# A change to a kernel

A Trainium2 kernel in raw Bass. Each change is traced through the code before it is run; then its result is given, and at the end why.

## The inputs

From the reference program:

~~~python
D_MODEL = 1024
BATCH = 1
SEQ = 256
DEPTH = 2
SGU_CHUNK = 128
SGU_GROUPS = 4
SGU_WIDTH = 512
SGU_GROUP_W = SGU_WIDTH // SGU_GROUPS
SSM_WIDTH = 512
SSM_GROUP = 16
SSM_GROUPS = SSM_WIDTH // SSM_GROUP
SSM_STATE = 64
DT_MIN = 0.001
DT_MAX = 0.1
ATT_HEADS = 8
HEAD_DIM = 64
ATT_WIDTH = ATT_HEADS * HEAD_DIM
MOBA_BLOCK = 256
MOBA_TOPK = 3
Q_CHUNK = 128
N_BRANCH = 3
IN_COLS = 2 * SGU_WIDTH + SSM_WIDTH + 3 * ATT_WIDTH + N_BRANCH * D_MODEL
D_FF = -(-8 * D_MODEL // (3 * 256)) * 256
DN_ALPHA = (2 * DEPTH) ** 0.25
DN_BETA = (8 * DEPTH) ** -0.25
LN_EPS = 1e-5
NEG_INF = -1e30
DEPTH_2 = 1
CTX_LEN = 256
GRID_W = 64
H_M = 8
D_HM = 64
W_M = H_M * D_HM
H_R = 8
D_HR = 64
W_R = H_R * D_HR
MIX_W = W_M + W_R
W_LORA = 64
A_LORA = 64
G_LORA = 128
CONV_K = 3
CONV_CH = 2 * W_M + 3 * W_R
SECTION_WIDTHS = (W_M, W_M, W_R, W_R, W_R, W_M, W_M, 4 * H_M, W_LORA, W_LORA, A_LORA, G_LORA)
IN_COLS_2 = sum(SECTION_WIDTHS)
CHUNK = 64
N_GROUPS = 4
E_PER_GROUP = 8
def setup_inputs(seed=0):
    out = dict(first_inputs(seed))
    for name, value in second_inputs(seed + 1).items():
        if name != "x":
            out[name + "_2"] = value
    return out
def setup_inputs(seed=0):
    import zlib
    import numpy as np
    out = dict(_drawn_inputs(seed))
    spreads = {}
    factors = {'sgu_ln_g': 5.478,
     'sgu_ln_b': 7.02,
     'sgu_b': 4.491,
     'ssm_lambda_re': 64.0,
     'ssm_lambda_im': 28.896,
     'ssm_log_dt': 27.24,
     'ssm_b_re': 37.44,
     'ssm_b_im': 35.856,
     'ssm_c_re': 23.56,
     'ssm_c_im': 30.296,
     'glu_b': 25.149,
     'm_bias_i_2': 3.523,
     'm_norm_w_2': 3.095,
     'r_kk_2': 35.754,
     'r_ka_2': 3.331,
     'r_norm_w_2': 3.056,
     'r_norm_b_2': 14.485,
     'ln2_b_2': 2.823,
     'rt_g_b_2': 4.578,
     'rt_e_b_2': 12.711}
    for name, (base, spread) in spreads.items():
        noise = np.random.default_rng([zlib.crc32(name.encode()), seed]).standard_normal(out[name].shape)
        drawn = base * np.exp(spread * noise) if base else spread * noise
        out[name] = jnp.asarray(drawn.astype(out[name].dtype))
    for name, factor in factors.items():
        out[name] = (out[name] * factor).astype(out[name].dtype)
    return out
~~~

## The kernel

This version passes the check below. Parts that the changes do not touch are left out, as marked.

~~~python
import math
from contextlib import ExitStack
import numpy as np
import concourse.bass as bass
from concourse import mybir
ALU = mybir.AluOpType
ACT = mybir.ActivationFunctionType
AX_X = mybir.AxisListType.X
F32 = mybir.dt.float32
P = 128
D = 1024
DC = D // P
# ... lines 13 to 21 left out
HD = 64
# ... lines 23 to 31 left out
SLOT = 4096
# ... lines 33 to 36 left out
DMAS = {"w13": 2, "pair_in": 2, "one_in": 2}
PAIR_SLOTS = 4
# ... lines 39 to 46 left out
    keys = [("xT", 0), ("xT", 1), ("v", 0), ("xT", 2), ("xT", 3), ("v", 1)] + [("ssm", i) for i in range(2)]
# ... lines 48 to 88 left out
        self.at, base = {}, [0] * n
# ... lines 90 to 102 left out
    def value(self, key, it, ago=0):
# ... lines 104 to 107 left out
    def __init__(self, sem, base=0, it=0, per=0):
        self.sem, self.base, self.it, self.per, self.n = sem, base, it, per, 0
    def count(self):
        self.n += 1
        return self.it * self.per + (self.base + self.n)
# ... lines 113 to 115 left out
class Kit:
    def __init__(self, nc, ctx, phases, events):
# ... lines 118 to 121 left out
        pairs = [ph for ph in phases if ph.name in ("first", "pairs")]
        self.ring = Tickets(ring, lambda ph: ph.units, SLOTS)
        self.landings = Tickets(ring, lambda ph: ph.units, SLOTS, lambda ph, key: DMAS.get(key[0], 1))
        own = Tickets(pairs, lambda ph: ph.units, PAIR_SLOTS)
        self.ring.at |= {key: (SLOTS + b, first, per) for key, (b, first, per) in own.at.items()}
        own = Tickets(pairs, lambda ph: ph.units, PAIR_SLOTS, lambda ph, key: DMAS.get(key[0], 1))
        self.landings.at |= {key: (SLOTS + b, first, per) for key, (b, first, per) in own.at.items()}
        sem = lambda name: ctx.enter_context(nc.semaphore(name))
# ... lines 130 to 135 left out
        self.sem = {name: sem(name) for name in events}
        self.psum = ctx.enter_context(nc.psum_tensor("psum", [P, BANKS, BANK], F32))
        self.slot = ctx.enter_context(nc.sbuf_tensor("ring", [P, SLOTS, SLOT], F32))
    def bank(self, key):
        return self.psum[:, self.banks.at[key][0], :]
    def full(self, key):
        return self.used_up(self.closes[key]) if key in self.closes else self.bank_filled[self.banks.at[key][0]]
    def full_count(self, key, it=0, ago=0):
        if key in self.closes:
            return self.ring.value(self.closes[key], it, ago)[1] + 1
        return self.fills.value(key, it, ago)[1]
    def empty(self, key):
        return self.bank_drained[self.banks.at[key][0]]
    def empty_count(self, key, it=0):
        return self.banks.value(key, it)[1]
    def drained_count(self, key, it=0, ago=0):
        return self.banks.value(key, it, ago)[1] + 1
    def used_up(self, key):
        return self.slot_used[self.ring.at[key][0]]
    def free_count(self, key, it=0):
# ... lines 156 to 158 left out
    def landed_count(self, key, it=0):
# ... lines 160 to 165 left out
    def count(self, name, it=0, n=None):
        unit = 16 if name.startswith("dma_") else 1
        n = self.per[name] if n is None else n
        return it * (self.per[name] * unit) + n * unit
# ... lines 170 to 175 left out
def layer_sync(sp, K, A):
    with sp.Fori(0, DEPTH) as l:
        one = bass.ds(l, 1)
        def par(dst, src, name="dma_params"):
            sp.dma_start(dst, src).then_inc(K.sem[name], 16)
        rows = lambda a: a[one].rearrange("a (k p) n -> p (a k) n", p=P)
        src = {"glu_w": A["glu_w"], "w_a": A["w_branch_a"], "w_b": A["w_branch_b"], "w_c": A["w_branch_c"]}
# ... lines 183 to 239 left out
def layer_tensor(pe, K):
# ... lines 241 to 243 left out
    pairs = cols(T)
    with pe.Fori(0, DEPTH) as l:
# ... lines 246 to 287 left out
        bank = K.bank(("vec", 0))
# ... lines 289 to 292 left out
        bank = K.bank(("wT", 0))
# ... lines 294 to 357 left out
        def attend_scores(h):
# ... lines 359 to 365 left out
            two = [(K.bank(("sc", h + i)), slice(i * HD, i * HD + HD)) for i in range(2)]
# ... lines 367 to 462 left out
        for key in banks:
# ... lines 464 to 487 left out
def layer_scalar(act, K):
    with act.Fori(0, DEPTH) as l:
        def drain(key, dst, fn=ACT.Copy, src=lambda bank: bank, **kw):
            act.wait_ge(K.full(key), K.full_count(key, l))
            act.activation(dst, src(K.bank(key)), fn, **kw).then_inc(K.empty(key), 1)
        pairs = lambda bank: bank.rearrange("p (k n) -> p k n", k=2)
# ... lines 494 to 529 left out
        K.link_act = Chain(K.act_done, 0, l, ACT_LINKS)
# ... lines 531 to 584 left out
        link = Chain(K.pool_done, 0, l, POOL_LINKS)
# ... lines 586 to 634 left out
def layer_vector(dve, K):
    with dve.Fori(0, DEPTH) as l:
        link = Chain(K.dve_done, 0, l, 0)
        link.per = K.dve_links
        V, sv = K.vec, K.sv
        tt_op, ts_op = dve.tensor_tensor, dve.tensor_scalar
# ... lines 641 to 707 left out
        def stats(src, mv, st, n):
# ... lines 709 to 711 left out
            dve.sem_inc(link.sem, 1)
            link.count()
            dve.bn_aggr(mv, st[:, 0:n, :].rearrange("p a b -> p (a b)")).then_inc(link.sem, 1)
# ... lines 715 to 760 left out
        for n in range(HEADS):
# ... lines 762 to 774 left out
            ts_op(K.negmax[:, b, :], K.negmax[:, b, :], -HD ** -0.5, None, ALU.mult).then_inc(K.sem["neg_max"], 1)
# ... lines 776 to 787 left out
        pairs = lambda bank: bank.rearrange("p (k n) -> p k n", k=2)
        def gated(x, i):
# ... lines 790 to 794 left out
            tt_op(out, g, pairs(K.bank(("br", x, i))), ALU.mult).then_inc(K.empty(("br", x, i)), 1)
# ... lines 796 to 836 left out
        for c in range(FFN_UNITS):
            dve.wait_ge(K.empty(("f1", c)), K.drained_count(("f1", c), l))
            dve.wait_ge(K.full(("f3", c)), K.full_count(("f3", c), l))
            tt_op(K.hT[:, 2 * c:2 * c + 2, :], pairs(K.silu[:, c % 2, :]), pairs(K.bank(("f3", c))), ALU.mult).then_inc(K.empty(("f3", c)), 1)
# ... lines 841 to 844 left out
HH = 8
ZS = 2
Z0 = 32
CH = 64
HP = HH // 2
# ... lines 850 to 866 left out
def mid_groups():
    keys = [("bvec", 0)]
# ... lines 869 to 873 left out
    keys += [("rv", c) for c in range(4)] + [("rr", i) for i in range(2)] + [("mk", c) for c in range(4)]
    keys += [("ss", 0), ("ss", 1)] + [("mq", i) for i in range(2)]
    keys += [("mv", i) for i in range(SB)] + [("ss", 2), ("ss", 3)] + [("bs", i) for i in range(2)] + [("mo2", i) for i in range(2)]
    keys += [("gT", 0)]
# ... lines 878 to 884 stand in the diff
    closes = {("mod_row", i): ("ada", i) for i in range(4)} | {("late_row", i): ("ada", c) for i, c in enumerate(LATE)}
    closes |= {("lg", 0): ("w2in", 7)}
    return closes | {("rk", 3): ("w2in", 3), ("rv", 3): ("w2in", 4), ("rr", 1): ("w2in", 2), ("mk", 3): ("w2in", 1),
                     ("mq", 1): ("w2in", 0), ("mv", 3): ("w2in", 5), ("mo2", 1): ("w2in", 6)}
# ... lines 889 to 896 stand in the diff
                keys += [("mr", c, z), ("m", c, z), ("nr", c, z)]
# ... lines 898 to 905 stand in the diff
                keys += [("st", c - 1, z)]
        if c == CHUNKS:
# ... lines 908 to 916 stand in the diff
        keys += [("wu", c, z) for z in range(ZS)]
    return keys
# ... lines 919 to 921 left out
    keys = [(k, hp) for k in ("ym", "yv") for hp in range(HP)]
# ... lines 923 to 936 left out
    keys = [("xg1", 0), ("first", 0), ("first", 1), ("in1", 0), ("putT1", 0), ("hidT1", 0), ("down1", 0)]
# ... lines 938 to 941 left out
    keys = [("in", 0), ("xg", 0), ("xg", 1), ("hidT", 0), ("in", 1), ("down", 0), ("hidT", 1), ("putT", 0), ("down", 1)]
# ... lines 943 to 948 left out
MID_EVENTS = dict(
    dma_vec=17, dma_ctx=1, dma_lora=3, silu_c=2, mod=1, nrm_var=2, nrm_std=2, nrm=2, gate_x=1, gate_ln=1, gates_ready=1,
    rk_center=4, rv_center=4, rr_center=4, mk_center=4, mq_center=4, pick=1, gate_w=1, h_m_done=1,
    conv_mk=4, conv_mq=4, kap_sq=4, ss_root=4, kh=4, bonus_in=2, cum=8,
# ... lines 953 to 959 stand in the diff
    planned=1, chosen_at=1,
    x5_var=2, x5_std=2, x5=2,
# ... lines 962 to 1005 left out
def mid_tensor(pe, K):
    ident = K.ident
    def product(out, pairs_, last=None):
        for i, (a, b) in enumerate(pairs_):
            ins = pe.matmul(out, a, b, start=i == 0, stop=i == len(pairs_) - 1)
        if last:
            ins.then_inc(K.full(last), 1)
# ... lines 1013 to 1017 left out
        bank = K.bank(key)
# ... lines 1019 to 1031 left out
    bank = K.bank(("bvec", 0))
# ... lines 1033 to 1064 left out
    bank = K.bank(("lw", 0))
    product(bank, [(w[:, kc, 32:160], K.hsT[:, kc, :]) for kc in range(DC)], ("lw", 0))
    pe.wait_ge(K.empty(("la", 0)), K.empty_count(("la", 0)))
    bank = K.bank(("la", 0))
    product(bank[0:64, :], [(w[:, kc, 160:224], K.hsT[:, kc, :]) for kc in range(DC)], ("la", 0))
    pe.wait_ge(K.empty(("lg", 0)), K.empty_count(("lg", 0)))
    bank = K.bank(("lg", 0))
# ... lines 1072 to 1094 left out
        bank = K.bank(("al", c))
# ... lines 1096 to 1105 left out
        bank = K.bank(("gl", i))
# ... lines 1107 to 1122 left out
    for i in range(SB):
        pe.wait_ge(K.empty(("mv", i)), K.empty_count(("mv", i)))
        bank = K.bank(("mv", i))
# ... lines 1126 to 1130 left out
        bank = K.bank(("bs", i))
# ... lines 1132 to 1134 left out
    def late_row(i):
        strips(K.c_strip_2, ("late_row", i), ("ada", LATE[i]))
    def late_col(i):
        row, key = ("late_row", i), ("late_col", i)
# ... lines 1139 to 1143 left out
    bank = K.bank(("gT", 0))
    n = Z0 + HH
    for i in range(SB):
        ins = pe.transpose(bank[:, i * n:(i + 1) * n], K.g_row[0:n, i * P:(i + 1) * P], ident[0:n, 0:n])
# ... lines 1148 to 1150 left out
    for i in range(SB):
        pe.wait_ge(K.empty(("mv", i)), K.drained_count(("mv", i)))
    for h in range(HH):
        rows, c = slice((h % 2) * HD, (h % 2) * HD + HD), h // 2
        pe.wait_ge(K.empty(("bG", h)), K.empty_count(("bG", h)))
        bank = K.bank(("bG", h))
# ... lines 1157 to 1168 left out
        hp = h // 2
        pe.wait_ge(K.empty(("em", hp)), K.empty_count(("em", hp)))
        bank = K.bank(("em", hp))
# ... lines 1172 to 1175 left out
        ins.then_inc(K.full(("em", hp)), 1)
        late_row(hp)
        pe.wait_ge(K.empty(("num", hp)), K.empty_count(("num", hp)))
        pe.wait_ge(K.empty(("den", hp)), K.empty_count(("den", hp)))
        num, den = K.bank(("num", hp)), K.bank(("den", hp))
# ... lines 1181 to 1195 stand in the diff
    late_col(4)
    for i in (5, 6, 7):
        late_row(i)
# ... lines 1199 to 1202 left out
    for hp in range(HP):
        pe.wait_ge(K.sem[ready], K.count(ready, 0, hp + 1))
        pe.wait_ge(K.empty((mean, hp)), K.empty_count((mean, hp)))
        bank = K.bank((mean, hp))
        pe.matmul(bank[:, 0:T], K.head_mean, src[:, hp, :], start=True, stop=True).then_inc(K.full((mean, hp)), 1)
    for hp in range(HP):
        pe.wait_ge(K.sem[squared], K.count(squared, 0, hp + 1))
        pe.wait_ge(K.empty((var, hp)), K.empty_count((var, hp)))
        bank = K.bank((var, hp))
# ... lines 1212 to 1217 left out
def mid_scalar(act, K):
    link = Chain(K.act_done, K.act_base)
    def drain(key, dst, fn=ACT.Copy, n=BANK, parts=slice(None), src=lambda b: b, **kw):
# ... lines 1221 to 1223 left out
    bank = K.bank(("bvec", 0))
    act.activation(K.vec2, bank[:, 0:P], ACT.Copy)
    act.activation(K.taps, bank[:, P:P + 9 * CONV_CHUNKS].rearrange("p (t c) -> p t c", c=CONV_CHUNKS), ACT.Copy).then_inc(
# ... lines 1227 to 1232 left out
    act.activation(K.c_strip.rearrange("p k (r n) -> p k r n", n=2), K.c_col.unsqueeze(2).broadcast_to([P, DC, STRIP // 2, 2]),
                   ACT.Copy).then_inc(K.sem["silu_c"], 1)
# ... lines 1235 to 1259 left out
        ins = act.activation(K.row_t[r, :], K.row_t[r, :], ACT.Ln, bias=1.0)
# ... lines 1261 to 1264 left out
    def centre(name, i, base, dst, n):
        act.wait_ge(K.full((name, i)), K.full_count((name, i)))
        bank = K.bank((name, i))
        if n == 1:
            act.activation(dst[:, i, :], bank, ACT.Copy, scale=K.taps[:, 4, base + i:base + i + 1]).then_inc(K.sem[name + "_center"], 1)
# ... lines 1270 to 1300 left out
    for i in range(SB):
        drain(("mv", i), K.mv[:, i, :])
# ... lines 1303 to 1305 left out
    def late_row(i):
        drain(("late_row", i), K.ss_root[:, i % 2, :])
    def late_col(i):
        drain(("late_col", i), K.late_raw[:, i, :], n=2 * (BANK // P))
# ... lines 1310 to 1315 left out
    for hp in range(HP):
        for z in range(ZS):
            for hh in range(2):
                h = 2 * hp + hh
                if hp >= 1 and z == hh == 0:
                    act.wait_ge(K.full(("den", hp - 1)), K.full_count(("den", hp - 1)))
# ... lines 1322 to 1327 left out
                if z == 1:
                    act.wait_ge(K.sem["expo"], K.count("expo", 0, turn_m(hp, z, hh)))
                    act.sem_inc(K.empty(("bG", h)), 1)
        if hp >= 1:
            act.wait_ge(K.sem["h_m"], K.count("h_m", 0, hp))
        drain(("em", hp), K.guard, ACT.Exp)
        late_row(hp)
        drain(("den", hp), K.den_abs, ACT.Abs)
# ... lines 1336 to 1345 left out
    for hp in range(HP):
# ... lines 1347 to 1350 left out
    for hp in range(HP):
# ... lines 1352 to 1356 left out
    link = Chain(K.pool_done, K.pool_base)
# ... lines 1358 to 1372 left out
        at = 0 if z == 0 else CH - 1
# ... lines 1374 to 1385 left out
    for hp in range(HP):
# ... lines 1387 to 1393 left out
    K.pool_base = link.base + link.n
def modulation(dve, K, link, m, sums):
    at = VROWS["b_ada"][0] + 24 * m
# ... lines 1397 to 1400 left out
def mid_vector(dve, K):
    link = Chain(K.dve_done, K.dve_base)
    tt_op, ts_op, stt = dve.tensor_tensor, dve.tensor_scalar, dve.scalar_tensor_tensor
# ... lines 1404 to 1442 left out
        ins = dve.tensor_copy(K.gate_w[:, :, Z0 * k:Z0 * k + HH], w[:, :, lo:lo + HH])
    ins.then_inc(K.sem["gate_w"], 1)
    dve.wait_ge(K.full(("lif", 0)), K.full_count(("lif", 0)))
    bank = K.bank(("lif", 0))
# ... lines 1447 to 1449 left out
        ins = ts_op(K.lf_row[r, :], bank[f, :], K.bias_f[f, :], None, ALU.add)
# ... lines 1451 to 1474 left out
        ins = tt_op(K.neg_m[r, :], K.neg_G[r, :], b[r, T:], ALU.subtract)
# ... lines 1476 to 1480 left out
    def conv(name, key, dst, c, base, lat_only):
        dve.wait_ge(K.full(key), K.full_count(key))
        bank = K.bank(key)
# ... lines 1484 to 1487 left out
        last = None
        for dy, dx in conv_taps():
            w = K.taps[:, 3 * (dy + 1) + dx + 1, base + c:base + c + 1]
            for ctx in ((False,) if lat_only or dy else (False, True)):
                if last is not None:
                    last.then_inc(link.sem, 1)
# ... lines 1494 to 1500 left out
                last = stt(out=o, in0=i, scalar=w, in1=o, op0=ALU.mult, op1=ALU.add)
# ... lines 1502 to 1522 left out
    for c in range(4):
        conv("rv", ("rv", c), K.rv, c, 16, False).then_inc(K.empty(("rv", c)), 1)
        dve.wait_ge(K.empty(("rv", c)), K.drained_count(("rv", c)))
    for c in range(4):
        last = conv("rr", ("rr", c // 2), K.r_T, c, 8, True)
        if c % 2 == 0:
            last.then_inc(link.sem, 1)
            dve.wait_ge(link.sem, link.count())
        else:
            last.then_inc(K.empty(("rr", c // 2)), 1)
# ... lines 1533 to 1539 left out
    for c in range(4):
        last = conv("mk", ("mk", c), K.km, c, 4, False)
        last.then_inc(K.empty(("mk", c)), 1)
        dve.wait_ge(K.empty(("mk", c)), K.drained_count(("mk", c)))
    dve.sem_inc(K.sem["conv_mk"], 4)
# ... lines 1545 to 1558 left out
    for c in range(4):
        last = conv("mq", ("mq", c // 2), K.qm, c, 0, True)
        if c % 2 == 0:
            last.then_inc(link.sem, 1)
            dve.wait_ge(link.sem, link.count())
        else:
            last.then_inc(K.empty(("mq", c // 2)), 1)
    dve.wait_ge(K.empty(("mq", 1)), K.drained_count(("mq", 1)))
    dve.sem_inc(K.sem["conv_mq"], 4)
    key_norm(2)
    key_norm(3)
    for i in range(2):
        dve.wait_ge(K.full(("bs", i)), K.full_count(("bs", i)))
        bank = K.bank(("bs", i)).rearrange("p (k n) -> p k n", k=2)
        tt_op(K.bonus[:, 2 * i:2 * i + 2, :], bank, K.rv[:, 2 * i:2 * i + 2, T:], ALU.mult).then_inc(K.empty(("bs", i)), 1)
# ... lines 1574 to 1577 left out
    for hp in range(HP):
        for z in range(ZS):
            for hh in range(2):
                h = 2 * hp + hh
                dve.wait_ge(K.sem["masked"], K.count("masked", 0, turn_m(hp, z, hh)))
# ... lines 1583 to 1589 left out
                if z == 1:
                    dve.wait_ge(K.empty(("qk", h, 0)), K.drained_count(("qk", h, 0)))
                    dve.wait_ge(K.empty(("qk", h, 1)), K.drained_count(("qk", h, 1)))
                    dve.sem_inc(K.sem["weights_m"], 1)
                else:
                    ins.then_inc(K.sem["weights_m"], 1)
        dve.wait_ge(K.empty(("em", hp)), K.drained_count(("em", hp)))
        dve.wait_ge(K.empty(("den", hp)), K.drained_count(("den", hp)))
# ... lines 1598 to 1601 left out
        dve.wait_ge(K.full(("num", hp)), K.full_count(("num", hp)))
        tt_op(K.guard, K.den_abs, K.bank(("num", hp)), ALU.mult).then_inc(K.empty(("num", hp)), 1)
        dve.wait_ge(K.empty(("num", hp)), K.drained_count(("num", hp)))
# ... lines 1605 to 1607 left out
    for hp in range(HP):
        ts_op(K.mixed[:, hp, :], K.hn_c[:, hp, :], col("m_norm_w", hp), None, ALU.mult).then_inc(link.sem, 1)
        dve.wait_ge(link.sem, link.count())
        ins = tt_op(K.mixed[:, hp, :], K.mixed[:, hp, :], K.mixed_gate[:, hp, :], ALU.mult)
# ... lines 1612 to 1616 left out
    K.dve_base = link.base + link.n
def head_norm_vector(dve, K, link, mean, var, centred, src, normed):
    for hp in range(HP):
# ... lines 1620 to 1622 left out
        dve.sem_inc(K.sem[centred], 1)
    for hp in range(HP):
# ... lines 1625 to 1631 left out
def chunk_at(c, z):
    first = (c // LAT) * T
# ... lines 1634 to 1639 stand in the diff
    return bank[:, 0:HP * n * CH].rearrange("p (u n t) -> p u n t", u=HP, n=n)
# ... lines 1641 to 1646 stand in the diff
        for u in range(HP):
            for i, (a, b) in enumerate(terms):
                for r in HEAD_ROWS:
                    ins = pe.matmul(bank[r, u, :], a[r, u], b[r, u], start=i == 0, stop=i == len(terms) - 1)
        ins.then_inc(K.full(key), 1)
    def drained(*keys):
        for key in keys:
            pe.wait_ge(K.empty(key), K.drained_count(key))
# ... lines 1655 to 1686 stand in the diff
            for i, (a, b) in enumerate(((zt_now, z_now), (z_now, zt_now))):
                if i == 0 and n == LEVELS - 1:
                    continue
                for u in range(HP):
                    for r in HEAD_ROWS:
                        ins = pe.matmul(bank[r, u, i, :], a[r, u], b[r, u], start=True, stop=True)
            ins.then_inc(K.full(key), 1)
# ... lines 1694 to 1713 stand in the diff
            each(("gr", c, z), 2, (t.wu[:, :, 0, :], t.own(c, RB, 2)))
        else:
# ... lines 1716 to 1726 stand in the diff
            terms = [(t.own(c, KT), vt), (t.own(c, BT), u0)]
# ... lines 1728 to 1733 stand in the diff
                inner(c, z)
# ... lines 1735 to 1741 stand in the diff
        if c == CHUNKS:
            break
        for n in range(1, LEVELS + 1):
# ... lines 1745 to 1750 stand in the diff
            solved(c, z)
def wkv_scalar(act, K):
# ... lines 1753 to 1759 stand in the diff
        cum = K.cum[:, z, :, at:at + CH]
        one = 1 if z == 0 else 0
        act.activation(t.p[:, c % 2, :, one:one + CH], cum, ACT.Exp, scale=-DECAY_SCALE)
        act.activation(t.p_inv, cum, ACT.Exp, scale=DECAY_SCALE).then_inc(K.sem["decay"], 1)
    def copy(key, dst, src):
        act.wait_ge(K.full(key), K.full_count(key))
        act.activation(dst, src, ACT.Copy).then_inc(K.empty(key), 1)
# ... lines 1767 to 1780 stand in the diff
                for z in range(ZS):
                    key = ("nv", c, z)
                    copy(key, K.wkv[z].own(c, NV), by_pair(K.bank(key), CH))
            if n in (2, 3) and c < CHUNKS - 1:
# ... lines 1785 to 1788 left out
def wkv_vector(dve, K):
    tt_op, stt = dve.tensor_tensor, dve.scalar_tensor_tensor
    spread = lambda a: a.unsqueeze(1).broadcast_to([P, HP, *a.shape[1:]])
    def hats(c, z):
        t, at = K.wkv[z], chunk_at(c, z)
        dve.wait_ge(K.sem["decay"], turn_of(c, z))
        p = t.p[:, c % 2]
        before, upto = (p[:, :, 0:CH], p[:, :, 1:CH + 1]) if z == 0 else (p[:, :, 1:CH + 1], p[:, :, 0:CH])
        kr = t.decayed(c, True)
        tt_op(kr[:, :, 0, :], K.kh[:, :, at:at + CH], before, ALU.mult)
        if c >= LAT:
            tt_op(kr[:, :, 1, :], K.r_T[:, :, at - T:at - T + CH], upto, ALU.mult)
        tt_op(t.kb, K.k_and_a[:, :, :, at:at + CH], t.p_inv.unsqueeze(1).broadcast_to([P, 2, HP, CH]), ALU.mult).then_inc(K.sem["hats"], 1)
    def inner(c, z):
        t, lat = K.wkv[z], c >= LAT
# ... lines 1804 to 1821 stand in the diff
        if c == CHUNKS - 1:
            out, add, n = t.gr[:, :, 0:1, :], t.r_and_one(c)[:, :, 0:1, :], 1
        elif c >= LAT:
# ... lines 1825 to 1827 left out
        tt_op(out, by_two(K.bank(key), n), add, ALU.add).then_inc(K.empty(key), 1)
    def outputs(c, z):
        t = K.wkv[z]
        if c >= LAT:
# ... lines 1832 to 1834 left out
            if c < LAT + LAT // 2:
                dve.tensor_copy(y, by_pair(K.bank(key), CH)).then_inc(K.empty(key), 1)
            else:
                before = ("y", 2 * LAT - 1 - (c - LAT), 1 - z)
                dve.wait_ge(K.empty(before), K.drained_count(before))
                tt_op(y, y, by_pair(K.bank(key), CH), ALU.add).then_inc(K.empty(key), 1)
        if c < CHUNKS - 1:
            key = ("st", c, z)
            last = t.p[:, c % 2, :, CH:CH + 1] if z == 0 else t.p[:, c % 2, :, 0:1]
# ... lines 1844 to 1856 stand in the diff
        for z in range(ZS):
            if c < CHUNKS:
# ... lines 1859 to 1874 left out
def wkv_tiles_gpsimd(pool, K):
    link = Chain(K.pool_done, K.pool_base)
# ... lines 1877 to 1881 left out
    pool.memset(K.masks.rearrange("p z n t -> p (z n t)"), 1.0).then_inc(link.sem, 1)
    pool.wait_ge(link.sem, link.count())
    pool.memset(K.one, 0.0).then_inc(link.sem, 1)
    pool.wait_ge(link.sem, link.count())
    for r in HEAD_ROWS:
# ... lines 1887 to 1893 left out
        pool.affine_select(out=K.one[r, :], in_=K.one[r, :], compare_op=ALU.not_equal, fill=1.0, base=0, pattern=[[-1, CH]],
                           channel_multiplier=1).then_inc(link.sem, 1)
# ... lines 1896 to 1903 stand in the diff
        pool.wait_ge(link.sem, link.count())
    K.pool_base = link.base + link.n
    pool.sem_inc(K.sem["wkv_tiles"], 1)
# ... lines 1907 to 1911 left out
        src = A["w_out_2"]
# ... lines 1913 to 1946 left out
        bank = K.bank(("out2", tt, hf))
# ... lines 1948 to 1962 left out
        bank = K.bank(("rt", tt))
# ... lines 1964 to 1992 left out
        ins = pe.matmul(out, K.earlier, K.chosen[:, tt, :], start=tt == 0, stop=True)
# ... lines 1994 to 2007 left out
def tail_scalar(act, K):
    def gate_rows(i):
# ... lines 2010 to 2015 left out
        for hf in range(2):
            act.wait_ge(K.full((name, hf)), K.full_count((name, hf)))
            act.activation(K.g_rows[:, i, hf * BANK:(hf + 1) * BANK], K.bank((name, hf)), ACT.Copy).then_inc(K.empty((name, hf)), 1)
# ... lines 2019 to 2039 left out
    for tt in range(TT):
        for hf in range(2):
# ... lines 2042 to 2044 left out
            act.activation(half, bank, ACT.Copy).then_inc(K.empty(("h2", tt, hf)), 1)
# ... lines 2046 to 2064 left out
def tail_vector(dve, K):
    link = Chain(K.dve_done, K.dve_base)
    tt_op, ts_op, stt = dve.tensor_tensor, dve.tensor_scalar, dve.scalar_tensor_tensor
    col = lambda name, i=0, n=1: K.vec2[:, VROWS[name][0] + i:VROWS[name][0] + i + n]
    for z in range(ZS):
        dve.wait_ge(K.empty(("y", CHUNKS - 1, z)), K.drained_count(("y", CHUNKS - 1, z)))
# ... lines 2071 to 2113 left out
    K.dve_base = link.base + link.n
def route(dve, K, link, tt):
    tt_op, ts_op, stt = dve.tensor_tensor, dve.tensor_scalar, dve.scalar_tensor_tensor
    dve.wait_ge(K.full(("rt", tt)), K.full_count(("rt", tt)))
    bank = K.bank(("rt", tt))
# ... lines 2119 to 2168 left out
    tt_op, ts_op, stt = dve.tensor_tensor, dve.tensor_scalar, dve.scalar_tensor_tensor
# ... lines 2170 to 2242 left out
    bank = K.bank(("xg1", 0))
# ... lines 2244 to 2256 left out
    bank = K.bank(("in1", 0))
    for kc in range(DC):
        pe.matmul(bank[0:PLACES, :], K.xg[:, kc, 0:PLACES], up[:, kc, :], start=kc == 0, stop=kc == DC - 1)
        ins = pe.matmul(bank[PLACES:P, :], K.xg[:, kc, 0:PLACES], gate[:, kc, :], start=kc == 0, stop=kc == DC - 1)
# ... lines 2261 to 2264 left out
        ins = pe.transpose(K.bank(("putT1", 0))[0:PLACES, tt * P:(tt + 1) * P], K.weight_at[:, tt, 0:PLACES], K.ident)
# ... lines 2266 to 2270 left out
        ins = pe.transpose(K.bank(("hidT1", 0))[:, kc * PLACES:(kc + 1) * PLACES], hid[:, kc, :], K.ident[0:PLACES, 0:PLACES])
# ... lines 2272 to 2276 left out
    bank = K.bank(("down1", 0))
# ... lines 2278 to 2344 left out
def pair_scalar(act, K):
# ... lines 2346 to 2360 left out
    with act.Fori(0, PAIRS) as i, act.If(i * 2 < blocks):
# ... lines 2362 to 2372 left out
        for q in range(2):
            act.wait_ge(K.full(("xg", q)), K.full_count(("xg", q), i))
            act.activation(K.xg[:, 4 * q:4 * q + 4, :], by_pair(K.bank(("xg", q))), ACT.Copy).then_inc(K.empty(("xg", q)), 1)
        hidden_turned(1)
        act.wait_ge(K.full(("putT", 0)), K.full_count(("putT", 0), i))
        act.activation(K.put_T.rearrange("p a b -> p (a b)"), K.bank(("putT", 0))[:, 0:T], ACT.Copy).then_inc(K.empty(("putT", 0)), 1)
# ... lines 2379 to 2381 left out
        ins = dve.tensor_scalar(K.hit[:, tt, 0, 0:n], slots, K.place[:, tt, 0:1], None, ALU.is_equal)
# ... lines 2383 to 2385 left out
        ins = dve.scalar_tensor_tensor(out=K.chosen_at[:, tt, 0:n], in0=slots, scalar=K.place[:, tt, 1:2], in1=K.hit[:, tt, 0, 0:n],
                                       op0=ALU.is_equal, op1=ALU.add)
# ... lines 2388 to 2397 left out
        ins = dve.tensor_tensor(K.weight_at[:, tt, 0:n], K.hit[:, tt, 1, 0:n], K.hit[:, tt, 2, 0:n], ALU.add)
# ... lines 2399 to 2407 left out
def pair_vector(dve, K):
    blocks = block_count(dve, K)
    link = Chain(K.place_done)
# ... lines 2411 to 2423 left out
    dve.sem_inc(K.empty(("in1", 0)), 1)
# ... lines 2425 to 2430 left out
    dve.sem_inc(K.empty(("down1", 0)), 1)
# ... lines 2432 to 2441 left out
    with dve.Fori(0, PAIRS) as i, dve.If(i * 2 < blocks):
        link = Chain(K.place_done, FIRST_LINKS, i, PLACE_LINKS)
        weigh(dve, K, link, 2 * PLACES, "weighted")
        def hidden(j):
# ... lines 2446 to 2449 left out
            dve.sem_inc(K.empty(("in", j)), 1)
        def out(j):
# ... lines 2452 to 2456 left out
            dve.sem_inc(K.empty(("down", j)), 1)
# ... lines 2458 to 2472 left out
        dve.sem_inc(link.sem, 1)
        link.count()
def finish_vector(dve, K):
    link = Chain(K.dve_done, K.dve_base)
# ... lines 2477 to 2492 left out
        self.sbuf, self.size, self.at, self.top = sbuf, size, 0, 0
# ... lines 2494 to 2504 left out
def layer_tiles(K, tile):
# ... lines 2506 to 2535 left out
    K.bbar_re, K.bbar_im = (h.rearrange("p a b -> p (a b)")[:, 0:ST * 32].rearrange("p (a b) -> p a b", a=ST)
                            for h in (K.h_re, K.h_im))
    K.angle, K.pool_tmp = tile(BANK), tile(2, BANK)
class Wkv:
    def __init__(self, tile):
        self.x = tile(HP * 17, CH).rearrange("p (u n) t -> p u n t", u=HP)
# ... lines 2542 to 2548 stand in the diff
        self.k, self.b = self.kb[:, 0], self.kb[:, 1]
    def powers(self, n):
        return self.x[:, :, 2 * (n % 2):2 * (n % 2) + 2, :]
    def own(self, c, i, n=1):
        at = 5 + 6 * (c % 2) + i
        return self.x[:, :, at, :] if n == 1 else self.x[:, :, at:at + n, :]
    def strict_out(self, c, lat):
        return self.x[:, :, 0:6 + 6 * (c % 2):5 + 6 * (c % 2), :] if lat else self.x[:, :, 0:1, :]
    def pairs_out(self, c, lat):
        return self.nk[:, :, 0:2 + c % 2:1 + c % 2, :] if lat else self.nk[:, :, 0:1, :]
# ... lines 2559 to 2564 stand in the diff
def flat(a):
    return a.rearrange("p a b -> p (a b)")
def split(a, n):
    return a.rearrange("p (a b) -> p a b", a=n)
def second_tiles(K, tile):
    K.head_ones, K.head_mean, K.masks, K.one, K.vec2 = tile(P), tile(P), tile(2 * ZS, CH), tile(CH), tile(P)
# ... lines 2571 to 2585 left out
    rest = tile.at
# ... lines 2587 to 2609 left out
    K.pick = pick.rearrange("p (z h) n -> p z h n", z=ZS)
    K.go_on = split(flat(pick[:, 0:ZS * S_ALL // P, :]), ZS)
    K.gate_w = pick[:, ZS * S_ALL // P:, :]
    assert ZS * S_ALL // P + DC <= ZS * HH
    K.g_col, K.taps, K.vrows2, K.crows = tile(SB, Z0 + HH), tile(9, CONV_CHUNKS), tile(P), tile(2, P)
    K.bias_i, K.bias_f = tile(1), tile(1)
    tile.at = rest
    K.wkv = [Wkv(tile) for _ in range(ZS)]
    K.sel, K.eps, K.g_col_2, K.late_raw = tile(2), tile(2), tile(2, DC), tile(len(LATE), 2 * (BANK // P))
    K.c_strip, K.c_strip_2 = (flat(a)[:, 0:DC * STRIP].rearrange("p (k r) -> p k r", r=STRIP) for a in (K.bonus, K.bonus_in))
    tile.at = rest
    K.chosen_at, K.weight_at, K.put_T, K.xg = tile(TT, P), tile(TT, P), tile(TT, P), tile(DC, P)
    K.p_silu = tile(2, D_EXPERT)
    assert tile.at <= tail
# ... lines 2624 to 2630 left out
    own = [tile(SLOT) for _ in range(2)]
# ... lines 2632 to 2637 left out
def constants(pool, K):
# ... lines 2639 to 2643 left out
    for credit in K.bank_drained + K.slot_used:
        pool.sem_inc(credit, 1)
# ... lines 2646 to 2649 left out
    pool.sem_inc(K.sem["params_free"], 1)
# ... lines 2651 to 2666 left out
def program(nc, A, out):
# ... lines 2668 to 2673 left out
    with ExitStack() as ctx:
# ... lines 2675 to 2725 left out
        def _(dve):
            for landed in (K.dma_x, K.dma_x_2):
                dve.wait_ge(landed, 16)
                dve.sem_inc(K.sem["x_in"], 2)
# ... lines 2730 to 2750 left out
~~~

## The check

Each version is built for the chip and then run in the instruction-level simulator with its race detector on. The run must end, and the outputs must be finite and agree with the reference within bounds. A version can fail by a data race, a semaphore race, a deadlock, NaN or inf, wrong values, a read of memory that it has not written, or a refusal by the build. The simulator fills memory that was never written with NaN and refuses most reads of bytes that still belong to an earlier tile.

## Change 1, to the kernel above

~~~diff
--- before.py
+++ after.py
@@ -878,7 +878,7 @@
     for h in range(HH):
         keys += [("bG", h), ("qk", h, 0), ("qk", h, 1)]
         if h % 2:
-            keys += [("em", h // 2), ("late_row", h // 2), ("num", h // 2), ("den", h // 2), ("late_col", h // 2)]
+            keys += [("em", h // 2), ("late_row", h // 2), ("den", h // 2), ("num", h // 2), ("late_col", h // 2)]
     keys += [("late_row", 4)] + [(k, hp) for k in ("hm", "hv") for hp in range(HP)] + [("late_col", 4)]
     return keys + [("late_row", 5), ("late_row", 6), ("late_col", 5), ("late_row", 7), ("late_col", 6), ("late_col", 7)]
 def mid_closes():
@@ -889,8 +889,9 @@
 LEVELS = 6
 CHUNKS = S_ALL // CH
 LAT = T // CH
+JOINED = range(2, LEVELS - 1)
 def wkv_groups():
-    keys = []
+    keys = [("vt", i) for i in range(CHUNKS // 2)]
     for c in range(CHUNKS + 1):
         for z in range(ZS):
             if c < CHUNKS:
@@ -898,8 +899,8 @@
             if c > 1:
                 keys += [("gr", c - 1, z)]
         for z in range(ZS):
-            if c < CHUNKS:
-                keys += [("t1", c, z), ("t2", c, z)]
+            if LAT <= c < CHUNKS:
+                keys += [("t1", c, z)]
             if c > LAT:
                 keys += [("y", c - 1, z)]
             if 0 < c < CHUNKS:
@@ -908,9 +909,11 @@
             break
         for n in range(1, LEVELS + 1):
             for z in range(ZS):
+                if n in JOINED:
+                    keys += [("pt", n, c, z)]
                 if n < LEVELS:
                     keys += [("pw", n, c, z)]
-                if n > 1:
+                if n > 1 and n not in JOINED:
                     keys += [("iv", n, c, z)]
             if n == 1:
                 keys += [("nv", c, z) for z in range(ZS)]
@@ -953,7 +956,8 @@
     expo=16, masked=16, weights_m=16, h_m=4, hm_sq=4, hm_nrm=4,
     hm_c=4, zeros=1, rows_clear=1, km=1, qm=1,
 )
-CHUNK_EVENTS = dict(wkv_tiles=1, decay=CHUNKS * ZS, hats=CHUNKS * ZS, inv_start=CHUNKS * ZS)
+CHUNK_EVENTS = dict(wkv_tiles=1, one_ready=1, decay=CHUNKS * ZS, hats=CHUNKS * ZS, inv_start=CHUNKS * ZS, strict=(CHUNKS + LAT) * ZS,
+                    pairs=LAT * ZS, z_copied=CHUNKS * ZS * len(JOINED))
 TAIL_EVENTS = dict(
     y_ready=4, y_c=4, y_sq=4, y_nrm=4, mixed_r=4, diag=2, dma_ln3=2, dma_rt=4, dma_ln5=2,
     x3_var=2, x3_std=2, x3=2, x4_var=2, x4_std=2, x4=2, rt_exp=2, rt_e2=2, route=2,
@@ -1181,15 +1185,15 @@
         for z in range(ZS):
             cols = slice(z * T, (z + 1) * T)
             pe.wait_ge(K.sem["weights_m"], K.count("weights_m", 0, turn_m(hp, z, 1)))
-            for bank, lhs in ((num, lambda s, hh: K.mv[:, s, hh * HD:(hh + 1) * HD]), (den, lambda s, hh: K.ones[:, 0:HD])):
+            for bank, lhs in ((den, lambda s, hh: K.ones[:, 0:HD]), (num, lambda s, hh: K.mv[:, s, hh * HD:(hh + 1) * HD])):
                 for s in range(SB):
                     for hh in (h - 1, h):
                         out = slice((hh % 2) * HD, (hh % 2) * HD + HD)
                         ins = pe.matmul(bank[out, cols], lhs(s, hh), K.st[:, hh % 2, z, s, :], start=s == 0, stop=s == SB - 1)
-                if bank is num:
+                if bank is den:
                     a = ins
-        a.then_inc(K.full(("num", hp)), 1)
-        ins.then_inc(K.full(("den", hp)), 1)
+        a.then_inc(K.full(("den", hp)), 1)
+        ins.then_inc(K.full(("num", hp)), 1)
         late_col(hp)
     late_row(4)
     head_norm_tensor(pe, K, "hm", "hv", "h_m", "hm_sq", K.mixed[:, 0:4, :])
@@ -1634,6 +1638,12 @@
     return first + (c % LAT) * CH if z == 0 else first + T - CH - (c % LAT) * CH
 def turn_of(c, z):
     return c * ZS + z + 1
+def strict_of(c, z):
+    return 2 * turn_of(c, z) if c < LAT else turn_of(c, z) + LAT * ZS
+def copied_of(n, c, z):
+    return (c * len(JOINED) + n - JOINED[0]) * ZS + z + 1
+def grown_by(n, c, z):
+    return ("pw" if n in JOINED else "iv", n, c, z)
 def by_pair(bank, n=P):
     return bank[:, 0:HP * n].rearrange("p (u n) -> p u n", u=HP)
 def by_two(bank, n=2):
@@ -1641,6 +1651,9 @@
 HEAD_ROWS = [slice(h * HD, (h + 1) * HD) for h in range(2)]
 def wkv_tensor(pe, K):
     one = K.one
+    def values_at(c, z):
+        at = chunk_at(c, z)
+        return K.rv[:, :, at:at + CH]
     def each(key, n, *terms):
         pe.wait_ge(K.empty(key), K.empty_count(key))
         bank = by_pair(K.bank(key), n * CH)
@@ -1655,32 +1668,51 @@
     def inner(c, z):
         t, lat = K.wkv[z], c >= LAT
         pe.wait_ge(K.sem["hats"], turn_of(c, z))
-        kr = t.decayed(c, lat)
-        each(("mr", c, z), 2 if lat else 1, (t.b, kr))
-        each(("m", c, z), 1, (t.decayed(c, False)[:, :, 0, :], t.b))
-        each(("nr", c, z), 2 if lat else 1, (t.k, kr))
+        kr = t.decayed(c, True) if lat else t.decayed_and_one(c)
+        each(("mr", c, z), 2, (t.b, kr))
+        key = ("m", c, z)
+        pe.wait_ge(K.empty(key), K.empty_count(key))
+        bank = by_two(K.bank(key))
+        for u in range(HP):
+            for r in HEAD_ROWS:
+                ins = pe.matmul(bank[r, u], t.decayed(c, False)[r, u, 0, :], t.b_and_one(u)[r], start=True, stop=True)
+        ins.then_inc(K.full(key), 1)
+        each(("nr", c, z), 2, (t.k, kr))
     def turned(c, z):
-        t = K.wkv[z]
-        at = chunk_at(c, z)
-        v, kr = K.rv[:, :, at:at + CH], t.decayed(c, False)[:, :, 0, :]
-        for name, two in (("t1", (t.b, t.k)), ("t2", (v, kr))):
-            key = (name, c, z)
-            pe.wait_ge(K.empty(key), K.empty_count(key))
-            bank = by_two(K.bank(key))
-            for i, src in enumerate(two):
-                for u in range(HP):
-                    for r in HEAD_ROWS:
-                        ins = pe.matmul(bank[r, u, i, :], src[r, u, :], one[r, :], start=True, stop=True)
-            ins.then_inc(K.full(key), 1)
+        t, key = K.wkv[z], ("t1", c, z)
+        pe.wait_ge(K.empty(key), K.empty_count(key))
+        bank = by_two(K.bank(key))
+        for i, src in enumerate((t.b, t.k)):
+            for u in range(HP):
+                for r in HEAD_ROWS:
+                    ins = pe.matmul(bank[r, u, i, :], src[r, u, :], one[r, :], start=True, stop=True)
+        ins.then_inc(K.full(key), 1)
+    def values_turned(i):
+        key = ("vt", i)
+        pe.wait_ge(K.empty(key), K.empty_count(key))
+        bank = by_two(K.bank(key))
+        for j in range(2):
+            at = (2 * i + j) * CH
+            for u in range(HP):
+                for r in HEAD_ROWS:
+                    ins = pe.matmul(bank[r, u, j, :], K.rv[r, u, at:at + CH], one[r, :], start=True, stop=True)
+        ins.then_inc(K.full(key), 1)
     def level(n, c, z):
         t = K.wkv[z]
         now = t.powers(n - 1)
         z_now, zt_now = now[:, :, 0, :], now[:, :, 1, :]
         if n == 1:
-            drained(("mr", c, z), ("m", c, z))
+            if c >= LAT:
+                drained(("mr", c, z))
+            pe.wait_ge(K.sem["strict"], strict_of(c, z))
+        elif n - 1 in JOINED:
+            drained(("pt", n - 1, c, z))
+            pe.wait_ge(K.sem["z_copied"], copied_of(n - 1, c, z))
         else:
             drained(("pw", n - 1, c, z))
-        if n < LEVELS:
+        if n in JOINED:
+            each(("pt", n, c, z), 1, (z_now, zt_now))
+        elif n < LEVELS:
             key = ("pw", n, c, z)
             pe.wait_ge(K.empty(key), K.empty_count(key))
             bank = by_two(K.bank(key))
@@ -1694,20 +1726,25 @@
         if n == 2:
             pe.wait_ge(K.sem["inv_start"], turn_of(c, z))
         elif n > 2:
-            drained(("iv", n - 1, c, z))
-        if n > 1:
+            drained(grown_by(n - 1, c, z))
+        if n in JOINED:
+            each(("pw", n, c, z), 2, (zt_now, t.power_and_inv(n - 1)))
+        elif n > 1:
             each(("iv", n, c, z), 1, (zt_now, t.inv))
     def values(c, z):
-        drained(("nr", c, z), ("t2", c, z))
+        if c >= LAT:
+            drained(("nr", c, z))
+        else:
+            pe.wait_ge(K.sem["pairs"], turn_of(c, z))
         t = K.wkv[z]
-        each(("nv", c, z), 1, (t.nk[:, :, 0, :], t.own(c, VT)))
+        each(("nv", c, z), 1, (t.nk[:, :, 0, :], values_at(c, z)))
     def solved(c, z):
         t = K.wkv[z]
-        drained(("iv", LEVELS, c, z), ("nv", c, z))
+        drained(("iv", LEVELS, c, z), ("nv", c, z), ("m", c, z))
         each(("wu", c, z), 2, (t.inv, t.own(c, KRT, 2)))
     def moved(c, z):
         t = K.wkv[z]
-        drained(("wu", c, z), ("t1", c, z))
+        drained(("wu", c, z), ("t1" if c >= LAT else "mr", c, z))
         if c == CHUNKS - 1:
             each(("gr", c, z), 1, (t.wu[:, :, 0, :], t.own(c, RB)))
         elif c >= LAT:
@@ -1716,11 +1753,13 @@
             each(("gr", c, z), 1, (t.wu[:, :, 0, :], t.own(c, BT)))
     def outputs(c, z):
         t = K.wkv[z]
-        u0, vt = t.wu[:, :, 1, :], t.own(c, VT)
+        u0, vt = t.wu[:, :, 1, :], values_at(c, z)
         if c > 0:
             drained(("gr", c, z), ("st", c - 1, z))
         else:
-            drained(("wu", c, z), ("t1", c, z))
+            drained(("wu", c, z), ("mr", c, z))
+        if c < LAT:
+            drained(("nr", c, z))
         if c >= LAT:
             each(("y", c, z), 1, (u0, t.own(c, RB)), (vt, t.nk[:, :, 1 + c % 2, :]), (t.s, t.gr[:, :, 0, :]))
         if c < CHUNKS - 1:
@@ -1728,6 +1767,9 @@
             if c > 0:
                 terms += [(t.gr[:, :, 1, :], t.s)]
             each(("st", c, z), 1, *terms)
+    pe.wait_ge(K.sem["one_ready"], K.count("one_ready"))
+    for i in range(CHUNKS // 2):
+        values_turned(i)
     for c in range(CHUNKS + 1):
         for z in range(ZS):
             if c < CHUNKS:
@@ -1735,7 +1777,7 @@
             if c > 1:
                 moved(c - 1, z)
         for z in range(ZS):
-            if c < CHUNKS:
+            if LAT <= c < CHUNKS:
                 turned(c, z)
             if c > 0:
                 outputs(c - 1, z)
@@ -1745,6 +1787,9 @@
             for z in range(ZS):
                 level(n, c, z)
             if n == 1:
+                if c == 0:
+                    for i in range(CHUNKS // 2):
+                        drained(("vt", i))
                 for z in range(ZS):
                     values(c, z)
         for z in range(ZS):
@@ -1753,7 +1798,7 @@
     def decay(c, z):
         t = K.wkv[z]
         if c > 0:
-            act.wait_ge(K.full(("t2", c - 1, z)), K.full_count(("t2", c - 1, z)))
+            act.wait_ge(K.full(("m", c - 1, z)), K.full_count(("m", c - 1, z)))
         if c > 1:
             act.wait_ge(K.empty(("st", c - 2, z)), K.drained_count(("st", c - 2, z)))
         at = chunk_at(c, z)
@@ -1767,14 +1812,31 @@
     act.wait_ge(K.sem["wkv_tiles"], K.count("wkv_tiles"))
     for z in range(ZS):
         decay(0, z)
+    for i in range(CHUNKS // 2):
+        copy(("vt", i), K.rv[:, :, 2 * i * CH:2 * (i + 1) * CH], by_pair(K.bank(("vt", i)), 2 * CH))
     for c in range(CHUNKS):
         for z in range(ZS):
+            t, strict = K.wkv[z], strict_of(c, z)
+            if c < LAT:
+                act.wait_ge(K.sem["strict"], strict - 1)
+                copy(("mr", c, z), t.own(c, BT), by_two(K.bank(("mr", c, z)))[:, :, 1, :])
+            act.wait_ge(K.sem["strict"], strict)
+            copy(("m", c, z), t.own(c, KRT), by_two(K.bank(("m", c, z)))[:, :, 1, :])
+        for z in range(ZS):
             t = K.wkv[z]
-            copy(("t1", c, z), t.own(c, BT, 2), by_two(K.bank(("t1", c, z))))
-            copy(("t2", c, z), t.own(c, VT, 2), by_two(K.bank(("t2", c, z))))
+            if c < LAT:
+                act.wait_ge(K.sem["pairs"], turn_of(c, z))
+                copy(("nr", c, z), t.own(c, KT), by_two(K.bank(("nr", c, z)))[:, :, 1, :])
+            else:
+                copy(("t1", c, z), t.own(c, BT, 2), by_two(K.bank(("t1", c, z))))
         for n in range(1, LEVELS):
             for z in range(ZS):
                 t, key = K.wkv[z], ("pw", n, c, z)
+                if n in JOINED:
+                    copy(("pt", n, c, z), t.powers(n)[:, :, 1, :], by_pair(K.bank(("pt", n, c, z)), CH))
+                    act.wait_ge(K.full(key), K.full_count(key))
+                    act.activation(t.powers(n)[:, :, 0, :], by_two(K.bank(key))[:, :, 0, :], ACT.Copy).then_inc(K.sem["z_copied"], 1)
+                    continue
                 last = slice(1 if n == LEVELS - 1 else 0, 2)
                 copy(key, t.powers(n)[:, :, last, :], by_two(K.bank(key))[:, :, last, :])
             if n == 1:
@@ -1804,18 +1866,23 @@
         n = 2 if lat else 1
         key = ("mr", c, z)
         dve.wait_ge(K.full(key), K.full_count(key))
-        tt_op(t.strict_out(c, lat), by_two(K.bank(key), n), spread(K.masks[:, z, 0:n, :]), ALU.mult).then_inc(K.empty(key), 1)
-        key = ("m", c, z)
-        dve.wait_ge(K.full(key), K.full_count(key))
-        tt_op(t.powers(0)[:, :, 1, :], by_pair(K.bank(key), CH), spread(K.masks[:, 1 - z, 0, :]), ALU.mult).then_inc(K.empty(key), 1)
-        dve.wait_ge(K.empty(("mr", c, z)), K.drained_count(("mr", c, z)))
+        ins = tt_op(t.strict_out(c, lat), by_two(K.bank(key))[:, :, 0:n, :], spread(K.masks[:, z, 0:n, :]), ALU.mult)
+        ins.then_inc(K.empty(key) if lat else K.sem["strict"], 1)
+        dve.wait_ge(K.full(("m", c, z)), K.full_count(("m", c, z)))
+        tt_op(t.powers(0)[:, :, 1, :], by_two(K.bank(("m", c, z)))[:, :, 0, :], spread(K.masks[:, 1 - z, 0, :]), ALU.mult).then_inc(
+            K.sem["strict"], 1)
+        if lat:
+            dve.wait_ge(K.empty(key), K.drained_count(key))
+        else:
+            dve.wait_ge(K.sem["strict"], strict_of(c, z) - 1)
         tt_op(t.inv, t.powers(0)[:, :, 0, :], spread(K.one), ALU.add).then_inc(K.sem["inv_start"], 1)
     def pairs(c, z):
         t, lat = K.wkv[z], c >= LAT
         n = 2 if lat else 1
         key = ("nr", c, z)
         dve.wait_ge(K.full(key), K.full_count(key))
-        tt_op(t.pairs_out(c, lat), by_two(K.bank(key), n), spread(K.masks[:, z, 0:n, :]), ALU.mult).then_inc(K.empty(key), 1)
+        ins = tt_op(t.pairs_out(c, lat), by_two(K.bank(key))[:, :, 0:n, :], spread(K.masks[:, z, 0:n, :]), ALU.mult)
+        ins.then_inc(K.empty(key) if lat else K.sem["pairs"], 1)
     def moved(c, z):
         t, key = K.wkv[z], ("gr", c, z)
         dve.wait_ge(K.full(key), K.full_count(key))
@@ -1844,13 +1911,14 @@
             dve.wait_ge(K.full(key), K.full_count(key))
             tt_op(t.s, by_pair(K.bank(key), CH), last.broadcast_to([P, HP, CH]), ALU.mult).then_inc(K.empty(key), 1)
     def grow(n, c, z):
-        t, key = K.wkv[z], ("iv", n, c, z)
+        t, key, last = K.wkv[z], grown_by(n, c, z), grown_by(n - 1, c, z)
         if n == 2:
             dve.wait_ge(K.sem["inv_start"], turn_of(c, z))
         else:
-            dve.wait_ge(K.empty(("iv", n - 1, c, z)), K.drained_count(("iv", n - 1, c, z)))
+            dve.wait_ge(K.empty(last), K.drained_count(last))
         dve.wait_ge(K.full(key), K.full_count(key))
-        tt_op(t.inv, t.inv, by_pair(K.bank(key), CH), ALU.add).then_inc(K.empty(key), 1)
+        more = by_two(K.bank(key))[:, :, 1, :] if n in JOINED else by_pair(K.bank(key), CH)
+        tt_op(t.inv, t.inv, more, ALU.add).then_inc(K.empty(key), 1)
     for z in range(ZS):
         hats(0, z)
     for c in range(CHUNKS + 1):
@@ -1896,8 +1964,11 @@
         pool.wait_ge(link.sem, link.count())
     pool.iota(K.rank, pattern=[[-1, EXPERTS]], base=EXPERTS, channel_multiplier=0, allow_small_or_imprecise_dtypes=True).then_inc(link.sem, 1)
     pool.wait_ge(link.sem, link.count())
+    pool.sem_inc(K.sem["one_ready"], 1)
     pool.wait_ge(K.sem["h_m_done"], K.count("h_m_done"))
     for t in K.wkv:
+        pool.tensor_copy(t.kb_and_one[:, 2 * HP, :], K.one).then_inc(link.sem, 1)
+        pool.wait_ge(link.sem, link.count())
         pool.tensor_copy(t.kr[:, :, 4, :], K.one.unsqueeze(1).broadcast_to([P, HP, CH])).then_inc(link.sem, 1)
         pool.wait_ge(link.sem, link.count())
         pool.memset(t.p.rearrange("p i u t -> p (i u t)"), 1.0).then_inc(link.sem, 1)
@@ -2542,7 +2613,8 @@
         self.nk = tile(HP * 3, CH).rearrange("p (u n) t -> p u n t", u=HP)
         self.kr = tile(HP * 5, CH).rearrange("p (u n) t -> p u n t", u=HP)
         self.wu, self.gr = (tile(HP * 2, CH).rearrange("p (u n) t -> p u n t", u=HP) for _ in range(2))
-        self.kb = tile(2 * HP, CH).rearrange("p (i u) t -> p i u t", i=2)
+        self.kb_and_one = tile(2 * HP + 1, CH)
+        self.kb = self.kb_and_one[:, 0:2 * HP, :].rearrange("p (i u) t -> p i u t", i=2)
         self.p = tile(2 * HP, CH + 1).rearrange("p (i u) t -> p i u t", i=2)
         self.p_inv, self.s = tile(HP, CH), tile(HP, CH)
         self.inv = self.x[:, :, 4, :]
@@ -2559,6 +2631,14 @@
     def decayed(self, c, lat):
         at = 2 * (c % 2)
         return self.kr[:, :, at:at + 2, :] if lat else self.kr[:, :, at:at + 1, :]
+    def decayed_and_one(self, c):
+        at = 2 * (c % 2)
+        return self.kr[:, :, at:5:4 - at, :]
+    def b_and_one(self, u):
+        return self.kb_and_one[:, HP + u:2 * HP + 1:HP - u, :]
+    def power_and_inv(self, n):
+        at = 2 * (n % 2)
+        return self.x[:, :, at:5:4 - at, :]
     def r_and_one(self, c):
         return self.kr[:, :, 1:5:3, :] if c % 2 == 0 else self.kr[:, :, 3:5, :]
 RB, BT, KT, VT, KRT, NV = range(6)
~~~

### Trace

1. Hunks in order.
- `mid_groups` and `mid_tensor`: `den` before `num` in keys, matmuls and `full` increments.
- `JOINED` = {2,3,4}. New bank keys `vt` and `pt`; `t2` is gone; `t1` only for c ≥ LAT; `iv` only at n=5,6.
- New events `one_ready`, `strict`, `pairs`, `z_copied`; `strict` and `z_copied` are counted by `strict_of` and `copied_of`.
- PE `inner`: [1|..] operands fold the transposes into `mr`, `m`, `nr`. `values_turned` reads `K.rv`. `level`, `values`, `solved`, `moved`, `outputs` get new waits.
- ACT: `decay` waits on `m`; `vt` is copied into `K.rv` in place; copies out of `mr`, `m`, `nr`, `pt`, `pw`.
- DVE: `inner`, `pairs`, `grow`.
- Pool: `one_ready`, and `one` copied into `kb_and_one`.
- `Wkv`: tile +64 floats, three strided views.

2. Sizes. T=256, CH=64, LAT=4, CHUNKS=8, HP=4. `by_two` with n=2 spans 4·2·64 = 512 floats, one bank. The two `Wkv` tiles take 2×256 B more inside the arena.

3. Views. `decayed_and_one`: c even gives 0:5:4 = {0,4}; c odd gives 2:5:2 = {2,4}; slot 4 is `one`. `b_and_one(u)`: u=0 gives 4:9:4 = {4,8}; u=3 gives 7:9:1 = {7,8}; slot 8 is `one`. `power_and_inv`: {0,4} or {2,4}, and `x[4]` is `inv`. Both `one` copies come before `wkv_tiles`, which ACT waits on, then `decay`→`hats`→PE `inner`. Written before the first read.

4. Values. For c<4 `mr` half 1 = bᵀ·1 = BT and `nr` half 1 = KT; `m` half 1 = krᵀ = KRT. `vt` i holds chunks 2i, 2i+1 turned; `chunk_at` is a multiple of 64, so `values_at` matches. For joined n: `pt` = zᵀ·zt, the old i=1 term; `pw` half 0 = ztᵀ·z, half 1 = ztᵀ·inv, the old `iv`. The algebra is unchanged.

5. `strict` counts. c<4 adds two per (c,z): `strict_of(0,0)`=2, `(3,1)`=16. c≥4 adds one: `(4,0)`=9+8=17, `(7,1)`=16+8=24 = (8+4)·2. Only DVE increments. `strict-1` names the `mr` read. `pairs` totals 8. `copied_of(2,0,0)`=1, `(2,0,1)`=2, `(4,7,1)`=48 = 8·2·3, in ACT's n-then-z order. The counts agree.

6. Do DVE and ACT meet in `mr`, `m`, `nr`? The Trainium skill, "PSUM — Partial Sum Buffer", states that two engines in one bank and quadrant collide, read against read and disjoint columns included. ACT waits `strict - 1` before `mr`, `strict` before `m`, and `pairs` before `nr`, each carried by the DVE read itself. These three are serial.

7. The same question for joined `pw`. ACT:
`act.wait_ge(K.full(key), ...)` then `act.activation(t.powers(n)[:, :, 0, :], by_two(K.bank(key))[:, :, 0, :], ...).then_inc(K.sem["z_copied"], 1)`.
DVE `grow`, with `key` = `("pw", n, c, z)`: it waits `inv_start` or `empty(last)`, then `full(key)`, reads half 1, and does `.then_inc(K.empty(key), 1)`.
No printed DVE line waits on `z_copied`, and no ACT line waits on `empty(pw n)`. First case n=2, c=0, z=0: PE raises `full(pw,2,0,0)`. ACT has the `pt` copy ahead, and `pt` filled earlier. DVE has `inv_start` already. Both then read all 128 partitions of one bank. The loop calling `grow` (lines 1859–1874) is left out, but the diff leaves it unchanged and `z_copied` is a new name, so it holds no such wait. The two reads are unordered.

8. The release of that bank. `empty(pw n)` is raised by DVE alone. The next PE writer waits only `empty_count`; it is ordered after ACT's read if PE has waited `z_copied` first. PE does so at `level(n+1,c,z)`. Keys between `pw(2,c,0)` and that point are `pt(2,1)`, `pw(2,1)`: two banks. A rotation over eight banks would not return that soon; `Tickets` is left out. This probably closes.

9. `inv` at joined levels. PE reads `inv` in `pw n` after `inv_start` (n=2) or `drained(grown_by(n-1))`. DVE rewrites it after `full(pw n)`. At n=5 `iv` waits `drained(pw 4)`, DVE's increment. ACT writes `powers(n)` in the opposite parity; the earlier PE readers at level n-1 finish before `full(pt n)`, since matmuls complete in order. Ordered.

10. `decay(c)` overwrites `p_inv`; `full(m,c-1)` follows PE's wait on `hats(c-1)`, which covers its reader. `hats(c)` overwrites `kb`, which `nr(c-1)` and `t1(c-1)` read after `m`. ACT issues `decay(c)` at n=2 or 3, after its copy waited `full(t1)` for c-1≥4, or `pairs` and `full(nr)` for c-1<4. The chain holds.

11. In-place `K.rv`. PE waits `one_ready` and reads `rv`. DVE wrote `rv` in `conv("rv")`; PE later waited `conv`-downstream events (`weights_m`, raised after those drains). ACT's `vt` write follows `wkv_tiles`, which follows `h_m_done`, later than the DVE `bonus` read of `rv`. That read raised `empty(bs)`, and reuse of that bank carries the order onward. Each copy waits `full(vt i)` for exactly its columns. PE reads again after `drained(vt)` at c=0, n=1. Closed.

12. New drains. For c<4 `outputs` waits `nr` (KT) and `mr` (BT); `solved` waits `m` (KRT). At c≥4, n=1, `drained(mr)` plus `strict` cover both powers. `own(c)` alternates parity; the ACT write for c follows `full` of `inner(c)`, after PE's `outputs(c-2)` and `moved(c-2)`. `moved(c-1)` reads the other parity. No gap appears.

13. Deadlock? ACT at chunk c waits `strict`, then `pairs`. DVE `inner(c,z)` needs only PE fills and its own counts. Held banks at most: `mr`, `m`, `nr`, `gr` ×2 = 8. `t1`, `y`, `st` then wait on `nr`/`gr` drains by DVE and on `mr`/`m` drains by ACT, which depend on `strict` only. The order of DVE calls is left out; the printed lines show no cycle.

14. `den`/`num` swap. PE waits both `empty` counts before either. `full(den)` now rises on the z=1 `den` group, before the z=1 `num` group. ACT uses `full(den, hp-1)` at the start of the next hp as a guard before refilling (lines 1322–1327 left out). The `num` matmuls still read `K.st[:, :, 1]` after that point. ACT's `drain(em)` and `late_row` do not follow `num`; the next `qk` fills are issued by PE after `num`. Whether the writer of `K.st` waits on those cannot be seen, so this is a possible second gap.

15. Weighing. Step 7 is present on every schedule: ACT and DVE read one PSUM bank, released by the same `full`, with nothing between them, first at `("pw",2,0,0)`. Step 14 would come earlier but rests on unseen lines, and it would also be a data race. Counts, views and values hold. The forecast is a race report for a PSUM bank conflict; a pass needs the detector to tolerate the two readers.

Verdict before the run: it fails with a data race (chance of passing: 20 in 100).

### Result

The version failed with a data race.

~~~text
PsumBankConflict: PSUM bank conflict (core 0): Activation READ(psum) and the earlier DVE READ(psum) both use PSUM bank 7, partitions 0-31, and nothing orders them: the earlier instruction is DVE instruction #872 and engine Activation is only synchronized with DVE instructions through #871.
Prior Instruction I-10757 : DVE TensorTensor wait:S[bank7_filled]>=39 out=[dt.float32@arena_set+22947:[[40856, 128], [1088, 4], [1, 64]]] in=[dt.float32@arena_set+22947:[[40856, 128], [1088, 4], [1, 64]], dt.float32@psum_set+3648:[[4096, 128], [128, 4], [1, 64]]] op=AluOpType.add  update:S[bank7_drained]++1
Current Instruction I-1916 : ACT Activation wait:S[bank7_filled]>=39 out=[dt.float32@arena_set+22691:[[40856, 128], [1088, 4], [1, 64]]] in=[dt.float32@psum_set+3584:[[4096, 128], [128, 4], [1, 64]], 0, 1, 0] func=ActivationFunctionType.Copy  update:S[z_copied]++1
~~~

## Trying a fix

Step 7 found this. I-1916 is ACT's half 0 copy at offset 3584, I-10757 DVE's half 1 add in `grow` at 3648; both wait only `bank7_filled` 39. The repair makes `grow` wait `z_copied`, so its `empty` also releases the bank after ACT's read.

~~~diff
--- before.py
+++ after.py
@@ -1918,4 +1918,6 @@
             dve.wait_ge(K.empty(last), K.drained_count(last))
         dve.wait_ge(K.full(key), K.full_count(key))
+        if n in JOINED:
+            dve.wait_ge(K.sem["z_copied"], copied_of(n, c, z))
         more = by_two(K.bank(key))[:, :, 1, :] if n in JOINED else by_pair(K.bank(key), CH)
         tt_op(t.inv, t.inv, more, ALU.add).then_inc(K.empty(key), 1)
~~~

`copied_of` follows ACT's n-then-z order, so each joined DVE read now follows its own ACT copy, and one drain credit covers both readers. ACT's copy needs only fills that `grow` already awaits. The new risk is a cycle through `decay`, which waits on the drain of `st`; that drain likely comes earlier in the left-out DVE order. The chunk phase beyond the first joined level has not yet been run, so a later fault may show. Chance of passing: 77 in 100.

The patched version passed the check.

The run confirms that a wait on `z_copied` in `grow` removes the reported conflict and brings no deadlock; the patched version was not run on a chip. It cures the fault and keeps the whole change. It gives up letting `grow` run before ACT's copy.

The forecast's "first joined level" fits the message: bank 7 at fill count 39 is `("pw", 2, 0, 0)`. Its order for `decay` and `st` rested on left-out lines. ACT could instead wait on `pw`'s drained count before its read; the bank's release after ACT's read would then rest on PE's wait on `z_copied`, as in step 8 (not run).

## Why change 1 failed

The rule comes from the Trainium skill, "PSUM — Partial Sum Buffer": two engines may not use one bank and quadrant at once, read against read and disjoint columns included.

Before the change each `pw` or `iv` bank had one reader: ACT for `pw`, DVE for `iv`. For `n in JOINED`, `each(("pw", n, c, z), 2, ...)` gives one bank two.

By that page, reads overlapping in time on a chip raise `PSUM_COLLISION` and mostly return wrong data (not run).

The trace in hindsight. Step 7 decided it, with the right pair of reads.

Step 12 is false in "`outputs` waits ... `mr`" for c<4: it does so only at c=0, and `moved` holds that wait for c=1 to 3. Step 13 is false in "`mr`/`m` drains by ACT": for c≥4, where `t1` and `y` exist, DVE drains `mr`. Its "ACT at chunk c waits `strict`, then `pairs`" holds only for c<4; from c=4 on ACT waits on the fill of `t1` instead of `pairs`.

Steps 8, 10, 11, 13 and 14 rested partly on left-out lines. The patched version keeps step 14's `den`/`num` swap and passes, so the check found no second gap there. Step 8's doubt is gone: DVE raises `empty` only after it has waited for ACT's read.

To carry over. When a change packs two results into one PSUM bank, list the engines that access each quadrant of that bank. Where two engines access the same bank and quadrant, something must order the two accesses, even two reads of disjoint columns. A fill semaphore on which both wait does not order them.
